# A change to a kernel

A Trainium2 kernel in Tile for eight cores. Each change is traced through the code before it is run; then its result is given, and at the end why.

## The inputs

From the reference program:

~~~python
D_MODEL = 1024
BATCH = 1
SEQ = 512
DEPTH = 1
MIX_WIDTH = D_MODEL
DA_HEADS = 4
DA_QK_DIM = 64
DA_V_DIM = 2 * DA_QK_DIM
DA_WIDTH = DA_HEADS * DA_V_DIM
RET_HEADS = 4
RET_QK_DIM = 64
RET_V_DIM = 2 * RET_QK_DIM
RET_WIDTH = RET_HEADS * RET_V_DIM
Q_BLOCK = 128
RET_CHUNK = 128
EPS = 1e-6
DA_Q_COLS = DA_HEADS * 2 * DA_QK_DIM
DA_K_COLS = DA_HEADS * 2 * DA_QK_DIM
DA_V_COLS = DA_WIDTH
DA_G_COLS = DA_WIDTH
RET_Q_COLS = RET_HEADS * RET_QK_DIM
RET_K_COLS = RET_HEADS * RET_QK_DIM
RET_V_COLS = RET_WIDTH
RET_G_COLS = RET_WIDTH
IN_WIDTH = DA_Q_COLS + DA_K_COLS + DA_V_COLS + DA_G_COLS + RET_Q_COLS + RET_K_COLS + RET_V_COLS + RET_G_COLS
CONV_WIDTH = D_MODEL
CONV_K = 3
N_Q_HEADS = 16
N_KV_HEADS = 4
HEAD_DIM = 64
ATTN_WIDTH = N_Q_HEADS * HEAD_DIM
KV_WIDTH = N_KV_HEADS * HEAD_DIM
WINDOW = 128
BLOCK = 128
N_BRANCHES = 2
NEG_INF = -1e30
IN_COLS = sum(IN_SIZES)
SPLIT_POINTS = tuple(int(c) for c in np.cumsum(IN_SIZES)[:-1])
def setup_float32(seed=0):
    out = dict(first_inputs(seed))
    for name, value in second_inputs(seed + 1).items():
        if name != "x":
            out[name + "_2"] = value
    return out
def setup_float32(seed=0):
    import zlib
    import numpy as np
    out = dict(_drawn_inputs(seed))
    spreads = {}
    factors = {'norm_w': 3.102,
     'q_norm_w': 8.0,
     'k_norm_w': 8.0,
     'lambda_q1': 64.0,
     'lambda_q2': 3.71,
     'lambda_k2': 5.695,
     'subln_w': 8.0,
     'q_norm_g_2': 39.417,
     'k_norm_g_2': 33.595,
     'sinks_2': 64.0,
     'gate_b_2': 64.0,
     'norm_g_2': 3.589}
    for name, (base, spread) in spreads.items():
        noise = np.random.default_rng([zlib.crc32(name.encode()), seed]).standard_normal(out[name].shape)
        drawn = base * np.exp(spread * noise) if base else spread * noise
        out[name] = __import__('jax').numpy.asarray(drawn.astype(out[name].dtype))
    for name, factor in factors.items():
        out[name] = (out[name] * factor).astype(out[name].dtype)
    return out
def setup_inputs():
    return {k: jnp.asarray(v).astype(jnp.bfloat16) for k, v in setup_float32(0).items()}
~~~

## The kernel

This version passes the check below. Parts that the changes do not touch are left out, as marked.

~~~python
import math
import numpy as np
from concourse import bass, mybir
from concourse.masks import make_identity
A = mybir.AluOpType
AF = mybir.ActivationFunctionType
AX = mybir.AxisListType
BF = mybir.dt.bfloat16
# ... lines 9 to 19 stand in the diff
    return {
        "conv_w_2": (None, None, ALL),
        "gate_b_2": (None, ALL),
        "sinks_2": (None, ALL),
        "ret_decay_fwd": (None, HEAD),
# ... lines 25 to 31 stand in the diff
    nc = tc.nc
    out = outs[0][0]
    pe, dve, act, pool_e, sp = nc.tensor, nc.vector, nc.scalar, nc.gpsimd, nc.sync
    def after(inst, trig):
        tc.add_manual_dep(
            inst.ins,
            trig.ins.name,
            mybir.DependencyInfo(mybir.DependencyClass.Sync, mybir.DependencyReason.DATA),
            reason="load yields the DMA queues to the exchange",
        )
    with tc.sbuf_pool(name="sb", bufs=1) as sb, tc.sbuf_pool(name="wk", bufs=2) as wk, tc.psum_pool(
        name="ps", bufs=6
    ) as pp, tc.psum_pool(name="pl", bufs=2) as pl:
        ph1_cm = tc.sbuf_pool(name="ph1", bufs=1)
        ph1, ph2 = ph1_cm.__enter__(), None
        def T(shape, dt, name):
            if name in KEEP:
                return sb.tile(shape, dt, name=name)
            return (ph2 if ph2 is not None else ph1).tile(shape, dt, name=name)
        def PS(shape, dt=F32, name="ps"):
            return pp.tile(shape, dt, name=name, tag="ps")
        def PL(shape, dt=F32, name="pl"):
            return pl.tile(shape, dt, name=name, tag="pl")
        def s64(ap):
            return ap.rearrange("p (s f) -> p s f", s=8)
# ... lines 57 to 75 stand in the diff
        slope_d = nc.inline_tensor(slopes, name="alibi_slopes")
        pid = sp.partition_id()
        hp = pid // 2
        w1 = T([128, 8, 576], BF, "w1")
        slope = T([128, 1], F32, "slope")
        def load1(lo, n, off):
            sp.dma_start(out=w1[:, :, lo : lo + n], in_=wv[:, :, bass.ds(off, n)])
# ... lines 83 to 93 stand in the diff
        wov = ins["w_out"][0].rearrange("(k p) c -> p k c", p=128)
        for k in range(0, 8, 2):
            sp.dma_start(out=wo[:, k : k + 2], in_=wov[:, k : k + 2])
        w2 = T([128, 8, 1152], BF, "w2")
        w2v = ins["w_in_2"][0].rearrange("(k p) c -> p k c", p=128)
        def load2(lo, n, off):
            return sp.dma_start(out=w2[:, :, lo : lo + n], in_=w2v[:, :, bass.ds(off, n)])
# ... lines 101 to 106 stand in the diff
        make_identity(nc, idb[:])
        rel_i = T([128, 896], I32, "rel_i")
        pool_e.iota(rel_i[:], [[1, 896]], base=-384, channel_multiplier=-1)
        def heat(n):
            p = PS([128, 512], name="heat")
            for _ in range(n):
                pe.matmul(p[:], warm[:, 0:128], warm[:], start=True, stop=True)
        heat(6)
        cf = T([128, 128], F32, "cf")
        dve.memset(cf[:], 1.0)
        ones_r = T([128, 128], F32R, "ones_r")
        dve.tensor_copy(ones_r[:], cf[:])
        epsw_r = T([128, 128], F32R, "epsw_r")
        dve.tensor_scalar(epsw_r[:], cf[:], 1e-6, None, A.mult)
        o1024_b = T([128, 128], BF, "o1024_b")
        dve.memset(o1024_b[:], 1.0 / 1024)
        o128_b = T([128, 128], BF, "o128_b")
        dve.memset(o128_b[:], 1.0 / 128)
        blk_r = T([128, 128], F32R, "blk_r")
        dve.memset(cf[0:64, 64:128], 0.0)
        dve.memset(cf[64:128, 0:64], 0.0)
        dve.tensor_scalar(blk_r[:], cf[:], 1.0 / 64, None, A.mult)
        eps = T([128, 1], F32, "eps")
        dve.memset(eps[:], 1e-6)
        ln8 = T([128, 1], F32, "ln8")
# ... lines 132 to 176 stand in the diff
        diag = T([128, 4, 128], F32R, "diag")
        dve.tensor_tensor(
            diag[:],
            idb[:].unsqueeze(1).to_broadcast([128, 4, 128]),
# ... lines 181 to 210 stand in the diff
        act.activation(rq[:], lnq[:], AF.Exp, scale=-0.5)
        lnv = T([128, 512], F32, "lnv")
        act.activation(lnv[:], Vb[:], AF.Ln)
        lnc = T([128, 4], F32, "lnc")
        act.activation(lnc[:], vbar[:], AF.Ln)
        rsb = T([128, 512], F32, "rsb")
        act.activation(rsb[:], lnv[:], AF.Exp, scale=-0.5)
        rsc = T([128, 4], F32, "rsc")
        act.activation(rsc[:], lnc[:], AF.Exp, scale=-0.5)
        act.preload_act_table_set(EXPTANH)
        qT = T([64, 512], F32R, "qT")
        kT = T([64, 512], F32R, "kT")
# ... lines 223 to 247 stand in the diff
        mx = T([128, 4], F32, "mx")
        ri = T([128, 4], F32, "ri")
        def da_scores(i):
            S = PS([128, 512], name="S")
            pe.matmul(S[:], nids[:], Bt[:, 384 - 128 * i : 896 - 128 * i], start=True, stop=False)
            pe.matmul(S[:], qT[:, i * 128 : (i + 1) * 128], kT[:], start=False, stop=True)
            dve.tensor_reduce(mx[:, i : i + 1], S[:], AX.X, A.max, negate=True)
            P = T([128, 512], BF, f"P{i}")
            act.activation(P[:], S[:], AF.Exp, bias=mx[:, i : i + 1], accum_out=sm[:, i : i + 1])
            return P
        def da_norm(i):
            dve.reciprocal(ri[:, i : i + 1], sm[:, i : i + 1])
            dg = T([128, 128], BF, f"dg{i}")
            dve.tensor_scalar(dg[:], idb[:], ri[:, i : i + 1], None, A.mult)
            return dg
        def da_t(i, P, dg):
            PT = PS([128, 4, 128], name="PT")
            for kt in range(4):
                pe.matmul(PT[:, kt], P[:, kt * 128 : (kt + 1) * 128], dg[:], start=True, stop=True)
            PTs = T([128, 4, 128], BF, f"PTs{i}")
            act.copy(PTs[:], PT[:])
            return PTs
        def da_pv(i, PTs):
            for kt in range(4):
                pe.matmul(
# ... lines 273 to 293 stand in the diff
            pe.matmul(RS[:], rkT[:, kt * 128 : (kt + 1) * 128], rqT[:], start=True, stop=True)
            Sm = T([128, 512], BF, f"Sm{kt}")
            dve.scalar_tensor_tensor(
# ... lines 297 to 373 stand in the diff
        dve.tensor_copy(col2[:], pcol2[:])
        lp = T([64, 2], F32, "lp")
        dve.tensor_tensor(lp[:, 0:1], col2[0:64, 20:21], col2[0:64, 21:22], A.mult)
        dve.tensor_tensor(lp[:, 1:2], col2[0:64, 22:23], col2[0:64, 23:24], A.mult)
        onesf = T([64, 128], F32, "onesf")
        dve.memset(onesf[:], 1.0)
        lps = PS([128, 2], name="lps")
        pe.matmul(lps[:], onesf[:], lp[:], start=True, stop=True)
        le = T([128, 2], F32, "le")
        act.activation(le[:], lps[:], AF.Exp)
        sub8 = T([128, 1], F32, "sub8")
        dve.tensor_scalar(sub8[:], col2[:, 16:17], 0.8, None, A.mult)
        nlam = T([128, 1], F32, "nlam")
        dve.scalar_tensor_tensor(nlam[:], le[:, 1:2], -0.2, le[:, 0:1], A.add, A.subtract)
        q2w = T([128, 1], F32, "q2w")
        dve.tensor_scalar(q2w[:], col2[:, 18:19], 0.125, None, A.mult)
# ... lines 390 to 415 stand in the diff
                x1[dt // 4][:, dt % 4],
# ... lines 417 to 430 stand in the diff
        m2 = PS([128, 64], name="m2")
        for a in range(2):
            act.activation(xs[:, 4 * a : 4 * a + 4], x1[a][:], AF.Square)
            dve.tensor_tensor(
                xg[:, a],
                x1[a][:],
                col2[:, 8 + 4 * a : 12 + 4 * a].unsqueeze(2).to_broadcast([128, 4, 64]),
                A.mult,
# ... lines 439 to 462 stand in the diff
                for a in range(2)
            ]
            for a in range(2):
# ... lines 466 to 491 stand in the diff
            v = ins[nm][0].rearrange("(k p) c -> p k c", p=128)
            for k in range(0, 8, 2):
                sp.dma_start(out=wt[:, k : k + 2], in_=v[:, k : k + 2])
# ... lines 495 to 507 stand in the diff
            half(p, lo, 0)
# ... lines 509 to 515 stand in the diff
            act.activation(sqq[0:n], p[0:n], AF.Square)
            return sqq
        def norm_r(sqq, n):
            mm = PS([128, 512], name="mm")
            pe.matmul(mm[0:n], blk_r[0:n, 0:n], sqq[0:n], start=True, stop=True)
            lnn = wk.tile([128, 512], F32, name="lnn")
            act.activation(lnn[0:n], mm[0:n], AF.Ln, bias=eps[0:n])
            rr = wk.tile([128, 512], F32, name="rr")
            act.activation(rr[0:n], lnn[0:n], AF.Exp, scale=-0.5)
            return rr
        half(qp, 0, 1)
        sqa = norm_sq(qp, 128)
        half(kvp, 128, 1)
        sqb = norm_sq(kvp, 64)
        half(cp, 256, 1)
        rr = norm_r(sqa, 128)
        rk = norm_r(sqb, 64)
        act.preload_act_table_set(EXPTANH)
        v2T = T([64, 512], BF, "v2T")
        dve.tensor_copy(v2T[:], kvp[64:128])
        q2T = T([128, 512], F32R, "q2T")
        k2T = T([128, 512], F32R, "k2T")
        dve.scalar_tensor_tensor(q2T[:], qp[:], q2w[:], rr[:], A.mult, A.mult)
        dve.scalar_tensor_tensor(k2T[0:64], kvp[0:64], col2[0:64, 19:20], rk[0:64], A.mult, A.mult)
        dve.tensor_copy(k2T[64:128], k2T[0:64])
        csb = T([128, 512], F32, "csb")
        act.copy(csb[:], cp[:])
        half(vp, 384, 1)
# ... lines 544 to 550 stand in the diff
        sm2 = T([128, 2, 4], F32, "sm2")
        es = T([128, 2, 4], F32, "es")
        ri2 = T([128, 2, 4], F32, "ri2")
        P2 = {}
        for pr in range(2):
            for hh in range(2):
                hs = slice(hh * 64, hh * 64 + 64)
                S = PS([128, 2, 256], name="S2")
                pe.matmul(
                    S[:].rearrange("p a b -> p (a b)"),
                    idb[:],
                    (msk0 if pr == 0 else msk)[:].rearrange("p a b c -> p (a b c)"),
                    start=True,
                    stop=False,
                    skip_group_check=True,
                )
                for j in range(2):
                    i = 2 * pr + j
                    lo = 128 if i == 0 else 0
                    pe.matmul(
                        S[:, j, lo:256],
                        q2T[hs, i * 128 : (i + 1) * 128],
                        k2T[hs, (i - 1) * 128 + lo : (i + 1) * 128],
                        start=False,
                        stop=j == 1,
                        skip_group_check=True,
                    )
                mm_ = wk.tile([128, 2], F32, name="mm_")
                dve.tensor_reduce(mm_[:], S[:], AX.X, A.max)
                nms = nm_[:, hh, 2 * pr : 2 * pr + 2]
                dve.tensor_scalar(nms, mm_[:], hdf[:, 2 + hh : 3 + hh], -1.0, A.max, A.mult)
                for j in range(2):
                    i = 2 * pr + j
                    Pt = T([128, 256], BF, f"P2_{hh}_{i}")
                    act.activation(
                        Pt[:], S[:, j], AF.Exp, bias=nm_[:, hh, i : i + 1], accum_out=sm2[:, hh, i : i + 1]
                    )
                    P2[hh, i] = Pt
        for hh in range(2):
            act.activation(es[:, hh], nm_[:, hh], AF.Exp, bias=hdf[:, 2 + hh : 3 + hh])
        sza = T([128, 512], F32, "sza")
        dve.scalar_tensor_tensor(sza[:], tza[:], 1.0, zap[:], A.add, A.mult)
        pv2 = PS([128, 4, 64], BF, "pv2")
        for t in range(4):
            pe.transpose(pv2[:, t], v2T[:, t * 128 : (t + 1) * 128], idb[0:64, 0:64])
        v2 = T([128, 4, 64], BF, "v2")
        dve.tensor_copy(v2[:], pv2[:])
        dve.tensor_tensor(sm2[:], sm2[:], es[:], A.add)
        dve.reciprocal(ri2[:], sm2[:])
        dg2 = T([128, 2, 4, 128], BF, "dg2")
        for hh in range(2):
            for i in range(4):
                dve.tensor_scalar(dg2[:, hh, i], idb[:], ri2[:, hh, i : i + 1], None, A.mult)
        pay3a = T([128, 8, 3, 64], BF, "pay3a")
        pay3b = T([128, 8, 64], BF, "pay3b")
        for gi in range(2):
            gp2 = proj(896 + 128 * gi)
            tg = wk.tile([128, 512], F32, name="tg")
            act.activation(tg[:], gp2[:], AF.Tanh, scale=0.5, bias=gbh[:, gi : gi + 1])
            dve.tensor_scalar(pay3a[:, :, 1 + gi, :], s64(tg[:]), 0.5, 0.5, A.mult, A.add)
        yc = PS([128, 512], name="yc")
        for j in range(3):
            pe.matmul(yc[:], dcw[:, j], cv[:, j : j + 512], start=j == 0, stop=j == 2)
        o2 = PL([128, 512])
        PT2s = {}
        for hh in range(2):
            for pr in range(2):
                PT = PS([128, 2, 2, 128], name="PT2")
                for j in range(2):
                    i = 2 * pr + j
                    for kt in range(2):
                        pe.matmul(
                            PT[:, j, kt],
                            P2[hh, i][:, kt * 128 : (kt + 1) * 128],
# ... lines 625 to 629 left out
                (act.copy if pr else dve.tensor_copy)(PTs[:], PT[:])
                PT2s[hh, pr] = PTs
        zp = PS([128, 512], name="zp")
        half(zp, 640, 0)
# ... lines 634 to 645 left out
        half(zp, 640, 1)
        dve.scalar_tensor_tensor(pay3a[:, :, 0, :], s64(o2[:]), 0.5, s64(sza[:]), A.mult, A.mult)
        ycs = T([128, 512], F32, "ycs")
        act.copy(ycs[:], yc[:])
        tz = T([128, 512], F32, "tz")
        act.activation(tz[:], zp[:], AF.Tanh, scale=0.5)
        sz = T([128, 512], F32, "sz")
        dve.scalar_tensor_tensor(sz[:], tz[:], 1.0, zp[:], A.add, A.mult)
        dve.scalar_tensor_tensor(sz[:], sz[:], 0.5, ycs[:], A.mult, A.mult)
        bp = proj(512)
        dve.tensor_tensor(pay3b[:], s64(bp[:]), s64(sz[:]), A.mult)
        rc3a = T([128, 8, 3, 64], BF, "rc3a")
        rc3b = T([128, 8, 64], BF, "rc3b")
        with tc.collective(replica_groups=G8, shared_outs=[rc3a[:], rc3b[:]], sems=2) as cc:
            s3a, s3b = cc.sems
            inca = cc.remote_dma_broadcast_einops(
                rc3a[:].rearrange("p r a f -> p r (a f)"),
                pay3a[:].rearrange("p s a f -> p s (a f)"),
                remote_sem=s3a,
                rearrange="R p S f -> S p R f",
            )
            incb = cc.remote_dma_broadcast_einops(
                rc3b[:], pay3b[:], remote_sem=s3b, rearrange="R p S f -> S p R f"
            )
            cc.wait_inc(s3a, inca, acquire=[rc3a[:]])
            cc.wait_inc(s3b, incb, acquire=[rc3b[:]])
        fo = [PL([128, 256]), PL([128, 256])]
        for q in range(2):
            for hf in range(2):
                for j in range(2):
                    pe.matmul(
                        fo[q][hf * 64 : hf * 64 + 64, j * 128 : (j + 1) * 128],
                        x1b[:, q * 4 + hf * 2 + j],
                        idb[:],
                        start=j == 0,
                        stop=False,
                        skip_group_check=True,
                    )
        mb = T([128, 4, 2, 64], F32, "mb")
        ma = T([128, 4, 2, 64], F32, "ma")
# ... lines 686 to 710 stand in the diff
                for hf in range(2):
                    lo = q * 512 + hf * 256
                    pe.matmul(
                        fo[q][hf * 64 : hf * 64 + 64],
                        mT[:, e],
                        wo2[:, e, lo : lo + 256],
                        start=False,
                        stop=e == 7,
                        skip_group_check=True,
                    )
            (act.copy if q else dve.tensor_copy)(fsb[q][:], fo[q][:])
        fin = [T([128, 8, 256], BF, "fin0"), T([128, 8, 256], BF, "fin1")]
        with tc.collective(replica_groups=G8, shared_outs=[f[:] for f in fin], sems=2) as cc:
            s4 = cc.sems
            inc = [
                cc.remote_dma_broadcast_einops(
                    fin[a][:], fsb[a][:], remote_sem=s4[a], repeat="R p f -> S p R f"
# ... lines 728 to 730 left out
            for a in range(2):
                cc.wait_inc(s4[a], inc[a], acquire=[fin[a][:]])
        ov = out.rearrange("(r j) (q h f) -> q h j r f", j=64, h=2, q=2)
        for q in range(2):
            sp.dma_start(out=ov[q, 0], in_=fin[q][0:64])
            act.dma_start(out=ov[q, 1], in_=fin[q][64:128])
        ph2_cm.__exit__(None, None, None)
~~~

## The check

Each version is built for the chip and then run in the instruction-level simulator with its race detector on. The run must end, and the outputs must be finite and agree with the reference within bounds. A version can fail by a data race, a semaphore race, a deadlock, NaN or inf, wrong values, a read of memory that it has not written, or a refusal by the build. The simulator fills memory that was never written with NaN and refuses most reads of bytes that still belong to an earlier tile. Tile gives a tile its slot at its first write; tiles of one tag take their slots in the order in which the code first writes them, while other ready work may be reordered; a deadlock over slots is found when the kernel is built.

## Change 1, to the kernel above

~~~diff
--- before.py
+++ after.py
@@ -9,11 +9,12 @@
 F32 = mybir.dt.float32
 F32R = mybir.dt.float32r
 I32 = mybir.dt.int32
+ET = mybir.EngineType
 ALL = ("core_a", "core_b", "hbm")
 HEAD = ("core_a", "core_b")
 KEEP = set(
     """idb blk_r eps hdf col2 stg2 hd wo w2 rcva rcvb u us ul ur ug mixT xs xg x1b l2 r2 xn xalla xallb rc3a rc3b
-    pay3a pay3b paya payb o1024_b o128_b lnh sub8 q2w gbh nlam x_own msk msk0 dcw warm le lp onesf""".split()
+    pay3a pay3b paya payb payg rcvg un o1024_b o128_b lnh sub8 q2w gbh nlam x_own msk msk0 dcw warm le lp onesf""".split()
 )
 G8 = [list(range(8))]
 def input_shard_spec():
@@ -25,7 +26,6 @@
         "ret_decay_bwd": (None, HEAD),
     }
 def kernel(tc, ins, outs):
-    ET = mybir.EngineType
     with tc.manual_schedule(engines={ET.PE, ET.Activation, ET.DVE, ET.SP}):
         body(tc, ins, outs)
 def body(tc, ins, outs):
@@ -57,19 +57,16 @@
         LNEXP, EXPTANH = "natural_log_exp_and_others", "exp_and_others"
         xv = ins["x"][0].rearrange("(t p) d -> p t d", p=128)
         wv = ins["w_in"][0].rearrange("(k p) c -> p k c", p=128)
-        stg = T([32, 128], BF, "stg")
-        dve.memset(stg[:], 0.0)
+        stg = T([8, 128], BF, "stg")
+        stgq = T([1, 128], BF, "stgq")
         x_nat = T([128, 4, 1024], BF, "x_nat")
         for j in range(4):
             js = slice(j * 256, (j + 1) * 256)
             sp.dma_start(out=x_nat[:, :, js], in_=xv[:, :, js])
+            if j == 0:
+                sp.dma_start(out=stg[0:8, :], in_=ins["norm_w"][0].rearrange("(k p) -> k p", p=128))
         hd = T([128, 4], BF, "hd")
         act.preload_act_table_set(LNEXP)
-        act.dma_start(out=stg[0:8, :], in_=ins["norm_w"][0].rearrange("(k p) -> k p", p=128))
-        act.dma_start(out=stg[8:9, 0:64], in_=ins["q_norm_w"][:, :])
-        act.dma_start(out=stg[8:9, 64:128], in_=ins["k_norm_w"][:, :])
-        act.dma_start(out=hd[:, 0:1], in_=ins["ret_decay_fwd"][0].partition_broadcast(128))
-        act.dma_start(out=hd[:, 1:2], in_=ins["ret_decay_bwd"][0].partition_broadcast(128))
         slopes = np.zeros((8, 128, 1), np.float32)
         for c in range(8):
             slopes[c] = -(2.0 ** (-2.0 * (c // 2 + 1)))
@@ -83,11 +80,15 @@
         load1(0, 64, pid * 64)
         load1(64, 64, pid * 64 + 512)
         sp.dma_start(out=slope[:], in_=slope_d[bass.ds(pid, 1)].rearrange("o p f -> (o p) f"))
+        sp.dma_start(out=hd[:, 0:1], in_=ins["ret_decay_fwd"][0].partition_broadcast(128))
+        sp.dma_start(out=hd[:, 1:2], in_=ins["ret_decay_bwd"][0].partition_broadcast(128))
+        sp.dma_start(out=stgq[0:1, 0:64], in_=ins["q_norm_w"][:, :])
+        sp.dma_start(out=stgq[0:1, 64:128], in_=ins["k_norm_w"][:, :])
         load1(128, 128, hp * 128 + 1024)
         load1(256, 64, pid * 64 + 2560)
-        load1(448, 128, pid * 128 + (pid // 4) * 1024 + 1536)
         load1(320, 64, hp * 64 + 2048)
         load1(384, 64, hp * 64 + 2304)
+        load1(448, 128, pid * 128 + (pid // 4) * 1024 + 1536)
         x_own = T([64, 1024], BF, "x_own")
         sp.dma_start(out=x_own[:], in_=ins["x"][0, bass.ds(pid * 64, 64), :])
         wo = T([128, 8, 1024], BF, "wo")
@@ -101,6 +102,25 @@
         load2(0, 128, pid * 128 + 4096)
         load2(128, 64, hp * 64 + 5120)
         load2(192, 64, hp * 64 + 5376)
+        load2(256, 128, pid * 128 + 2048)
+        smalls = [
+            (8, 16, 0, 128, ins["norm_g_2"][0].rearrange("(k p) -> k p", p=128)),
+            (16, 17, 0, 128, ins["subln_w"][:, :]),
+            (18, 19, 0, 64, ins["q_norm_g_2"][:, :]),
+            (18, 19, 64, 128, ins["q_norm_g_2"][:, :]),
+            (19, 20, 0, 64, ins["k_norm_g_2"][:, :]),
+            (20, 21, 0, 64, ins["lambda_q1"][:, :]),
+            (21, 22, 0, 64, ins["lambda_k1"][:, :]),
+            (22, 23, 0, 64, ins["lambda_q2"][:, :]),
+            (23, 24, 0, 64, ins["lambda_k2"][:, :]),
+            (24, 27, 0, 128, ins["conv_w_2"][0]),
+            (27, 29, 0, 128, ins["gate_b_2"][0].rearrange("(k p) -> k p", p=128)),
+        ]
+        stg2 = T([32, 128], BF, "stg2")
+        pool_e.memset(stg2[:], 0.0)
+        for a, b, lo, hi, src in smalls:
+            sp.dma_start(out=stg2[a:b, lo:hi], in_=src)
+        sp.dma_start(out=hd[:, 2:4], in_=ins["sinks_2"][0].partition_broadcast(128))
         warm = T([128, 512], BF, "warm")
         dve.memset(warm[:], 0.0)
         idb = T([128, 128], BF, "idb")
@@ -132,45 +152,60 @@
         dve.memset(ln8[:], math.log(0.125))
         lnh = T([128, 1], F32, "lnh")
         dve.memset(lnh[:], math.log(0.5))
+        Bt = T([128, 896], F32R, "Bt")
+        act.activation(Bt[:], rel_i[:], AF.Abs)
         xTr = T([128, 8, 512], F32R, "xTr")
         xTb = T([128, 8, 512], BF, "xTb")
+        w1r = T([128, 8, 128], F32R, "w1r")
         ssq = T([128, 2, 4], F32, "ssq")
-        pcol = PS([128, 32], BF, "pcol")
-        col = T([128, 32], F32, "col")
+        pcol = PS([128, 8], BF, "pcol")
+        col = T([128, 8], F32, "col")
         nw = col[:, 0:8]
-        for k in range(8):
+        hdf = T([128, 4], F32, "hdf")
+        ab = T([128, 2], F32, "ab")
+        lg = T([128, 2], F32, "lg")
+        nlg = T([128, 1], F32, "nlg")
+        qkw = T([128, 1], F32, "qkw")
+        qk = PL([128, 512])
+        def squares(c):
+            for t in range(4):
+                sqd = wk.tile([128, 512], BF, name="sqd")
+                act.activation(
+                    sqd[:], x_nat[:, t, c * 512 : c * 512 + 512], AF.Square, accum_out=ssq[:, c, t : t + 1]
+                )
+        def qkmm(k):
+            pe.matmul(qk[:], w1r[:, k], xTr[:, k], start=k == 0, stop=k == 7)
+        def transp(k):
             pt = PS([128, 4, 128], BF, "pt")
             for t in range(4):
                 pe.transpose(pt[:, t], x_nat[:, t, k * 128 : (k + 1) * 128], idb[:])
             if k == 0:
-                pe.transpose(pcol[:], stg[:], idb[0:32, 0:32])
+                pe.transpose(pcol[:], stg[:], idb[0:8, 0:8])
                 dve.tensor_copy(col[:], pcol[:])
-            if k in (6, 7):
+            if k == 7:
+                squares(1)
                 act.mul(xTr[:, k], pt[:].rearrange("p t f -> p (t f)"), nw[:, k : k + 1])
+                act.activation(ab[:], hd[:, 0:2], AF.Abs)
+                act.activation(ab[:], ab[:], AF.Exp, scale=-1.0)
+                act.activation(ab[:], ab[:], AF.Ln, bias=1.0)
             else:
                 dve.tensor_scalar(
                     xTr[:, k], pt[:].rearrange("p t f -> p (t f)"), nw[:, k : k + 1], None, A.mult
                 )
             pool_e.tensor_copy(xTb[:, k], xTr[:, k])
-            if k in (3, 7):
-                for t in range(4):
-                    sqd = wk.tile([128, 512], BF, name="sqd")
-                    act.activation(
-                        sqd[:],
-                        x_nat[:, t, (k // 4) * 512 : (k // 4) * 512 + 512],
-                        AF.Square,
-                        accum_out=ssq[:, k // 4, t : t + 1],
-                    )
-        qkw = T([128, 1], F32, "qkw")
-        dve.tensor_scalar(qkw[0:64], col[0:64, 8:9], 0.125, None, A.mult)
-        dve.tensor_copy(qkw[64:128], col[64:128, 8:9])
-        w1r = T([128, 8, 128], F32R, "w1r")
-        for a in range(2):
-            dve.tensor_copy(w1r[:, :, a * 64 : a * 64 + 64], w1[:, :, a * 64 : a * 64 + 64])
-        hdf = T([128, 4], F32, "hdf")
-        dve.tensor_copy(hdf[:, 0:2], hd[:, 0:2])
-        nids = T([128, 128], F32R, "nids")
-        dve.tensor_scalar(nids[:], idb[:], slope[:], None, A.mult)
+            if k in (3, 4):
+                a = slice((k - 3) * 64, (k - 3) * 64 + 64)
+                dve.tensor_copy(w1r[:, :, a], w1[:, :, a])
+        squares(0)
+        with tc.manual_schedule(engines={ET.Pool}):
+            for k in range(8):
+                transp(k)
+                if k in (0, 1, 2, 3, 4):
+                    heat(1)
+        pq = PS([128, 2], BF, "pq")
+        pe.transpose(pq[:, 0:1], stgq[:], idb[0:1, 0:1])
+        for k in range(8):
+            qkmm(k)
         vbar = T([128, 4], F32, "vbar")
         dve.tensor_tensor(vbar[:], ssq[:, 0], ssq[:, 1], A.add)
         dve.tensor_scalar(vbar[:], vbar[:], 1.0 / 1024, 1e-6, A.mult, A.add)
@@ -181,30 +216,40 @@
             vbar[:].unsqueeze(2).to_broadcast([128, 4, 128]),
             A.mult,
         )
+        dve.tensor_scalar(qkw[0:64], pq[0:64, 0:1], 0.125, None, A.mult)
+        dve.tensor_copy(qkw[64:128], pq[64:128, 0:1])
+        nids = T([128, 128], F32R, "nids")
+        dve.tensor_scalar(nids[:], idb[:], slope[:], None, A.mult)
+        dve.tensor_copy(hdf[:, 0:2], hd[:, 0:2])
+        dve.scalar_tensor_tensor(lg[:], hdf[:, 0:2], 0.0, ab[:], A.min, A.subtract)
+        dve.tensor_scalar(nlg[:], lg[:, 1:2], -1.0, None, A.mult)
+        ra = T([128, 896], F32, "ra")
+        rb = T([128, 896], F32, "rb")
+        pool_e.tensor_scalar(ra[:], rel_i[:], lg[:, 0:1], None, A.mult)
+        pool_e.tensor_scalar(rb[:], rel_i[:], nlg[:], None, A.mult)
+        pool_e.tensor_tensor(rb[:], ra[:], rb[:], A.min)
         diag2 = diag[:].rearrange("p t f -> p (t f)")
-        qk = PL([128, 512])
-        for k in range(8):
-            pe.matmul(qk[:], w1r[:, k], xTr[:, k], start=k == 0, stop=k == 7)
-        ms = PS([128, 512], name="ms")
-        pe.matmul(ms[:], epsw_r[:], diag2, start=True, stop=False)
-        Vb = PS([128, 512], name="Vb")
-        pe.matmul(Vb[:], ones_r[:], diag2, start=True, stop=True)
-        ab = T([128, 2], F32, "ab")
-        act.activation(ab[:], hdf[:, 0:2], AF.Abs)
-        act.activation(ab[:], ab[:], AF.Exp, scale=-1.0)
-        act.activation(ab[:], ab[:], AF.Ln, bias=1.0)
-        lg = T([128, 2], F32, "lg")
-        dve.scalar_tensor_tensor(lg[:], hdf[:, 0:2], 0.0, ab[:], A.min, A.subtract)
-        nlg = T([128, 1], F32, "nlg")
-        dve.tensor_scalar(nlg[:], lg[:, 1:2], -1.0, None, A.mult)
-        rb = T([128, 896], F32, "rb")
-        dve.tensor_scalar(rb[:], rel_i[:], nlg[:], None, A.mult)
-        dve.scalar_tensor_tensor(rb[:], rel_i[:], lg[:, 0:1], rb[:], A.mult, A.min)
-        Bt = T([128, 896], F32R, "Bt")
-        act.activation(Bt[:], rel_i[:], AF.Abs)
         sq = T([128, 512], F32R, "sq")
         act.activation(sq[:], qk[:], AF.Square)
+        ms = PS([128, 512], name="ms")
+        Vb = PS([128, 512], name="Vb")
+        V = T([128, 4, 256], BF, "V")
+        pvs = [PS([128, 2, 192], name="pv") for _ in range(2)]
+        def v_mm(t):
+            for k in range(8):
+                pe.matmul(
+                    pvs[t // 2][:, t % 2],
+                    xTb[:, k, t * 128 : (t + 1) * 128],
+                    w1[:, k, 128:320],
+                    start=k == 0,
+                    stop=k == 7,
+                )
+        v_mm(0)
+        pe.matmul(ms[:], epsw_r[:], diag2, start=True, stop=False)
         pe.matmul(ms[:], blk_r[:], sq[:], start=False, stop=True)
+        pe.matmul(Vb[:], ones_r[:], diag2, start=True, stop=True)
+        for t in range(1, 4):
+            v_mm(t)
         lnq = T([128, 512], F32, "lnq")
         act.activation(lnq[:], ms[:], AF.Ln)
         rq = T([128, 512], F32, "rq")
@@ -223,25 +268,18 @@
         dve.scalar_tensor_tensor(kT[:], qk[64:128], qkw[64:128], rq[64:128], A.mult, A.mult)
         for lo, hi in ((0, 128), (128, 512)):
             dve.scalar_tensor_tensor(qT[:, lo:hi], qk[0:64, lo:hi], qkw[0:64], rq[0:64, lo:hi], A.mult, A.mult)
-        V = T([128, 4, 256], BF, "V")
-        for t in range(4):
-            ts = slice(t * 128, (t + 1) * 128)
-            pv = PS([128, 192], name="pv")
-            for k in range(8):
-                pe.matmul(pv[:], xTb[:, k, ts], w1[:, k, 128:320], start=k == 0, stop=k == 7)
-            act.mul(V[:, t, 0:128], pv[:, 0:128], rsc[:, t : t + 1])
-            act.mul(
-                V[:, t, 128:256].rearrange("p (a b) -> p a b", a=2),
-                pv[:, 128:192].unsqueeze(1).to_broadcast([128, 2, 64]),
-                rsc[:, t : t + 1],
-            )
-        gp = PS([128, 512], name="gp")
-        for k in range(8):
-            pe.matmul(gp[:], w1[:, k, 448:576], xTb[:, k], start=k == 0, stop=k == 7)
-        gs = T([128, 512], F32, "gs")
-        dve.tensor_tensor(gs[:], gp[:], rsb[:], A.mult)
-        th = T([128, 512], F32, "th")
-        paya = T([128, 8, 2, 64], BF, "paya")
+        def v_evac(t, on_act):
+            pv = pvs[t // 2][:, t % 2]
+            dst = V[:, t, 128:256].rearrange("p (a b) -> p a b", a=2)
+            src = pv[:, 128:192].unsqueeze(1).to_broadcast([128, 2, 64])
+            if on_act:
+                act.mul(V[:, t, 0:128], pv[:, 0:128], rsc[:, t : t + 1])
+                act.mul(dst, src, rsc[:, t : t + 1])
+            else:
+                dve.tensor_scalar(V[:, t, 0:128], pv[:, 0:128], rsc[:, t : t + 1], None, A.mult)
+                dve.tensor_scalar(dst, src, rsc[:, t : t + 1], None, A.mult)
+        paya = T([128, 8, 64], BF, "paya")
+        payg = T([128, 8, 64], BF, "payg")
         payb = T([128, 8, 64], BF, "payb")
         oT = PL([128, 512])
         sm = T([128, 4], F32, "sm")
@@ -273,21 +311,22 @@
                     oT[:, i * 128 : (i + 1) * 128], V[:, kt, 0:128], PTs[:, kt], start=kt == 0, stop=kt == 3
                 )
         P0 = da_scores(0)
-        act.activation(th[:], gs[:], AF.Tanh, scale=0.5)
         P1 = da_scores(1)
         rqk = PS([128, 512], name="rqk")
         for k in range(8):
             pe.matmul(rqk[:], w1[:, k, 320:448], xTb[:, k], start=k == 0, stop=k == 7)
+        dg0 = da_norm(0)
+        PT0 = da_t(0, P0, dg0)
+        dg1 = da_norm(1)
+        rqT = T([64, 512], BF, "rqT")
+        rkT = T([64, 512], BF, "rkT")
+        act.copy(rkT[:], rqk[64:128])
+        dve.tensor_tensor(rqT[:], rqk[0:64], rsb[0:64], A.mult)
+        P2 = da_scores(2)
+        P3 = da_scores(3)
         W = T([128, 896], F32, "W")
         act.activation(W[:], rb[:], AF.Exp, bias=ln8[:])
-        rqT = T([64, 512], BF, "rqT")
-        rkT = T([64, 512], BF, "rkT")
-        dve.tensor_tensor(rqT[:], rqk[0:64], rsb[0:64], A.mult)
-        act.copy(rkT[:], rqk[64:128])
-        P2 = da_scores(2)
-        P3 = da_scores(3)
-        pool_e.tensor_tensor(th[:], th[:], gs[:], A.mult)
-        pool_e.tensor_tensor(paya[:, :, 1, :], s64(th[:]), s64(gs[:]), A.add)
+        PT1 = da_t(1, P1, dg1)
         rs_t = []
         def ret_s(kt):
             RS = PS([128, 512], name="RS")
@@ -297,77 +336,35 @@
                 Sm[:], RS[:], rsc[:, kt : kt + 1], W[:, 384 - 128 * kt : 896 - 128 * kt], A.mult, A.mult
             )
             rs_t.append(Sm)
-        dg0 = da_norm(0)
-        dg1 = da_norm(1)
-        PT0 = da_t(0, P0, dg0)
-        PT1 = da_t(1, P1, dg1)
         ret_s(0)
         ret_s(1)
         dg2 = da_norm(2)
+        dg3 = da_norm(3)
+        for t in range(4):
+            v_evac(t, t >= 2)
+        gp = PS([128, 512], name="gp")
+        for k in range(8):
+            pe.matmul(gp[:], w1[:, k, 448:576], xTb[:, k], start=k == 0, stop=k == 7)
+        ret_s(2)
+        ret_s(3)
         PT2 = da_t(2, P2, dg2)
-        ret_s(2)
-        dg3 = da_norm(3)
         PT3 = da_t(3, P3, dg3)
-        da_pv(0, PT0)
-        da_pv(1, PT1)
-        ret_s(3)
-        da_pv(2, PT2)
-        da_pv(3, PT3)
+        for i in range(4):
+            da_pv(i, (PT0, PT1, PT2, PT3)[i])
+        gs = T([128, 8, 64], F32, "gs")
+        th = T([128, 8, 64], F32, "th")
+        for a in range(2):
+            h = slice(4 * a, 4 * a + 4)
+            dve.tensor_tensor(gs[:, h], s64(gp[:])[:, h], s64(rsb[:])[:, h], A.mult)
+            act.activation(th[:, h], gs[:, h], AF.Tanh, scale=0.5)
+        for a in range(2):
+            h = slice(4 * a, 4 * a + 4)
+            dve.scalar_tensor_tensor(payg[:, h], th[:, h], 1.0, gs[:, h], A.add, A.mult)
+        act.copy(payb[:], s64(oT[:]))
         rO = PS([128, 512], name="rO")
         for kt in range(4):
             pe.matmul(rO[:], V[:, kt, 128:256], rs_t[kt][:], start=kt == 0, stop=kt == 3)
-        act.copy(payb[:], s64(oT[:]))
-        dve.tensor_copy(paya[:, :, 0, :], s64(rO[:]))
-        act.preload_act_table_set(LNEXP)
-        rcva = T([128, 8, 2, 64], BF, "rcva")
-        rcvb = T([128, 8, 64], BF, "rcvb")
-        with tc.collective(replica_groups=G8, shared_outs=[rcva[:], rcvb[:]], sems=2) as cc:
-            s1a, s1b = cc.sems
-            inca = cc.remote_dma_broadcast_einops(
-                rcva[:].rearrange("p r a f -> p r (a f)"),
-                paya[:].rearrange("p s a f -> p s (a f)"),
-                remote_sem=s1a,
-                rearrange="R p S f -> S p R f",
-            )
-            incb = cc.remote_dma_broadcast_einops(
-                rcvb[:], payb[:], remote_sem=s1b, rearrange="R p S f -> S p R f"
-            )
-            cc.wait_inc(s1a, inca, acquire=[rcva[:]])
-            cc.wait_inc(s1b, incb, acquire=[rcvb[:]])
-            trig1 = cc.last_trigger
-        after(load2(256, 128, pid * 128 + 2048), trig1)
-        load2(384, 128, pid * 128)
-        load2(768, 128, pid * 128 + 5632)
-        load2(896, 128, pid * 256 + 6656)
-        smalls = [
-            (8, 16, 0, 128, ins["norm_g_2"][0].rearrange("(k p) -> k p", p=128)),
-            (16, 17, 0, 128, ins["subln_w"][:, :]),
-            (18, 19, 0, 64, ins["q_norm_g_2"][:, :]),
-            (18, 19, 64, 128, ins["q_norm_g_2"][:, :]),
-            (19, 20, 0, 64, ins["k_norm_g_2"][:, :]),
-            (20, 21, 0, 64, ins["lambda_q1"][:, :]),
-            (21, 22, 0, 64, ins["lambda_k1"][:, :]),
-            (22, 23, 0, 64, ins["lambda_q2"][:, :]),
-            (23, 24, 0, 64, ins["lambda_k2"][:, :]),
-            (24, 27, 0, 128, ins["conv_w_2"][0]),
-            (27, 29, 0, 128, ins["gate_b_2"][0].rearrange("(k p) -> k p", p=128)),
-        ]
-        stg2 = T([32, 128], BF, "stg2")
-        pool_e.memset(stg2[:], 0.0)
-        for a, b, lo, hi, src in smalls:
-            pool_e.dma_start(out=stg2[a:b, lo:hi], in_=src)
-        pool_e.dma_start(out=hd[:, 2:4], in_=ins["sinks_2"][0].partition_broadcast(128))
-        heat(8)
-        x1 = [PL([128, 4, 64]), PL([128, 4, 64])]
-        for dt in range(8):
-            pe.matmul(
-                x1[dt // 4][:, dt % 4],
-                x_own[:, dt * 128 : (dt + 1) * 128],
-                idb[0:64, 0:64],
-                start=dt % 4 == 0,
-                stop=False,
-                skip_group_check=True,
-            )
+        act.copy(paya[:], s64(rO[:]))
         pcol2 = PS([128, 32], BF, "pcol2")
         pe.transpose(pcol2[:], stg2[:], idb[0:32, 0:32])
         col2 = T([128, 32], F32, "col2")
@@ -390,26 +387,55 @@
         gbh = T([128, 2], F32, "gbh")
         dve.tensor_scalar(gbh[:], col2[:, 27:29], 0.5, None, A.mult)
         dve.tensor_copy(hdf[:, 2:4], hd[:, 2:4])
+        act.preload_act_table_set(LNEXP)
+        rcva = T([128, 8, 64], BF, "rcva")
+        rcvb = T([128, 8, 64], BF, "rcvb")
+        rcvg = T([128, 8, 64], BF, "rcvg")
+        pairs = [(rcvg, payg), (rcvb, payb), (rcva, paya)]
+        with tc.collective(replica_groups=G8, shared_outs=[r[:] for r, _ in pairs], sems=3) as cc:
+            s1 = cc.sems
+            inc = [
+                cc.remote_dma_broadcast_einops(r[:], p[:], remote_sem=sm_, rearrange="R p S f -> S p R f")
+                for (r, p), sm_ in zip(pairs, s1)
+            ]
+            for (r, _), sm_, n in zip(pairs, s1, inc):
+                cc.wait_inc(sm_, n, acquire=[r[:]])
+            trig1 = cc.last_trigger
+        after(load2(384, 128, pid * 128), trig1)
+        load2(768, 128, pid * 128 + 5632)
+        load2(896, 256, pid * 256 + 6656)
+        load2(640, 128, pid * 128 + 3072)
+        x1 = [PL([128, 4, 64]), PL([128, 4, 64])]
+        for dt in range(8):
+            pe.matmul(
+                x1[dt // 4][:, dt % 4],
+                x_own[:, dt * 128 : (dt + 1) * 128],
+                idb[0:64, 0:64],
+                start=dt % 4 == 0,
+                stop=False,
+                skip_group_check=True,
+            )
+        heat(6)
         u = T([128, 8, 64], BF, "u")
         us = T([128, 8, 64], BF, "us")
-        ug = T([128, 8, 64], F32, "ug")
         ul = T([128, 8, 64], F32, "ul")
         ur = T([128, 8, 64], F32, "ur")
         mixT = T([128, 8, 64], BF, "mixT")
         um = PS([128, 8, 64], name="um")
-        dve.tensor_copy(u[0:64, 4:8], rcva[0:64, 0::2, 0, :])
-        dve.tensor_copy(u[64:128, 4:8], rcva[64:128, 1::2, 0, :])
         dve.scalar_tensor_tensor(u[:, 0:4], rcvb[:, 1::2], nlam[:], rcvb[:, 0::2], A.mult, A.add)
+        dve.tensor_copy(u[0:64, 4:8], rcva[0:64, 0::2])
+        dve.tensor_copy(u[64:128, 4:8], rcva[64:128, 1::2])
+        un = T([128, 8, 64], F32, "un")
         R, D = slice(4, 8), slice(0, 4)
-        for h in (R, D):
+        for h in (D, R):
             act.activation(us[:, h], u[:, h], AF.Square)
             pe.matmul(um[:, h], o128_b[:], us[:, h], start=True, stop=True)
-        dve.tensor_tensor(ug[:, R], u[:, R], rcva[:, R, 1, :], A.mult)
-        dve.scalar_tensor_tensor(ug[:, D], u[:, D], sub8[:], rcva[:, D, 1, :], A.mult, A.mult)
-        for h in (R, D):
+        dve.scalar_tensor_tensor(un[:, D], u[:, D], sub8[:], rcvg[:, D], A.mult, A.mult)
+        dve.tensor_tensor(un[:, R], u[:, R], rcvg[:, R], A.mult)
+        for h in (D, R):
             act.activation(ul[:, h], um[:, h], AF.Ln, bias=eps[:])
             act.activation(ur[:, h], ul[:, h], AF.Exp, scale=-0.5, bias=lnh[:])
-            dve.tensor_tensor(mixT[:, h], ug[:, h], ur[:, h], A.mult)
+            dve.tensor_tensor(mixT[:, h], un[:, h], ur[:, h], A.mult)
         heat(4)
         def x1mm(dt, e):
             pe.matmul(
@@ -417,14 +443,14 @@
                 wo[:, e, dt * 128 : (dt + 1) * 128],
                 mixT[:, e],
                 start=False,
-                stop=e == 3,
+                stop=e == 7,
                 skip_group_check=True,
             )
-        for e in (4, 5, 6, 7):
+        for e in range(4):
             for dt in range(8):
                 x1mm(dt, e)
         for dt in range(8):
-            for e in range(4):
+            for e in range(4, 8):
                 x1mm(dt, e)
         xs = T([128, 8, 64], BF, "xs")
         xg = T([128, 2, 4, 64], F32, "xg")
@@ -439,24 +465,25 @@
             )
             for dt in range(4 * a, 4 * a + 4):
                 pe.matmul(m2[:], o1024_b[:], xs[:, dt], start=dt == 0, stop=dt == 7)
-        heat(14)
+        heat(8)
         l2 = T([128, 64], F32, "l2")
         act.activation(l2[:], m2[:], AF.Ln, bias=eps[:])
         r2 = T([128, 64], F32, "r2")
         act.activation(r2[:], l2[:], AF.Exp, scale=-0.5)
-        xn = T([128, 2, 4, 64], BF, "xn")
-        for a in range(2):
-            dve.tensor_tensor(xn[:, a], xg[:, a], r2[:].unsqueeze(1).to_broadcast([128, 4, 64]), A.mult)
+        xn = T([128, 8, 64], BF, "xn")
+        xg8 = xg[:].rearrange("p a b f -> p (a b) f")
+        for a, b in ((0, 2), (2, 8)):
+            dve.tensor_tensor(xn[:, a:b], xg8[:, a:b], r2[:].unsqueeze(1).to_broadcast([128, b - a, 64]), A.mult)
         x1b = T([128, 8, 64], BF, "x1b")
         for a in range(2):
             act.copy(x1b[:, 4 * a : 4 * a + 4], x1[a][:])
-        xall = [T([128, 8, 256], BF, "xalla"), T([128, 8, 256], BF, "xallb")]
+        xall = [T([128, 8, 128], BF, "xalla"), T([128, 8, 384], BF, "xallb")]
         with tc.collective(replica_groups=G8, shared_outs=[xall[0][:], xall[1][:]], sems=2) as cc:
             s2 = cc.sems
             inc = [
                 cc.remote_dma_broadcast_einops(
                     xall[a][:],
-                    xn[:, a].rearrange("p a b -> p (a b)"),
+                    xn[:, 2 * a : 2 + 6 * a].rearrange("p a b -> p (a b)"),
                     remote_sem=s2[a],
                     repeat="R p f -> S p R f",
                 )
@@ -466,26 +493,25 @@
                 cc.wait_inc(s2[a], inc[a], acquire=[xall[a][:]])
             trig2 = cc.last_trigger
         msk = T([128, 2, 2, 128], BF, "msk")
-        pool_e.memset(msk[:], 0.0)
         msk0 = T([128, 2, 2, 128], BF, "msk0")
-        for j in range(2):
-            pool_e.affine_select(
-                msk[:, j, 0], msk[:, j, 0], [[1, 128]], A.is_gt, -1e30, base=0, channel_multiplier=-1
-            )
-            pool_e.affine_select(
-                msk[:, j, 1], msk[:, j, 1], [[-1, 128]], A.is_ge, -1e30, base=0, channel_multiplier=1
-            )
-        pool_e.tensor_copy(msk0[:], msk[:])
-        pool_e.memset(msk0[:, 0, 0], -1e30)
+        with tc.issue_after(trig1.ins):
+            pool_e.memset(msk[:], 0.0)
+            for j in range(2):
+                pool_e.affine_select(
+                    msk[:, j, 0], msk[:, j, 0], [[1, 128]], A.is_gt, -1e30, base=0, channel_multiplier=-1
+                )
+                pool_e.affine_select(
+                    msk[:, j, 1], msk[:, j, 1], [[-1, 128]], A.is_ge, -1e30, base=0, channel_multiplier=1
+                )
+            pool_e.tensor_copy(msk0[:], msk[:])
+            pool_e.memset(msk0[:, 0, 0], -1e30)
         dcw = T([128, 3, 128], BF, "dcw")
         for j in range(3):
             dve.tensor_scalar(dcw[:, j], idb[:], col2[:, 24 + j : 25 + j], None, A.mult)
         ph1_cm.__exit__(None, None, None)
         ph2_cm = tc.sbuf_pool(name="ph2", bufs=1, reuse_waits="tile")
         ph2 = ph2_cm.__enter__()
-        after(load2(1024, 128, pid * 256 + 6784), trig2)
-        load2(640, 128, pid * 128 + 3072)
-        load2(512, 128, pid * 128 + 1024)
+        after(load2(512, 128, pid * 128 + 1024), trig2)
         tails = []
         for nm in ("w_attn_out_2", "w_conv_out_2", "w_out_2"):
             wt = T([128, 8, 1024], BF, nm)
@@ -495,13 +521,10 @@
             tails.append(wt)
         wa, wc, wo2 = tails
         def half(p, lo, a):
-            for k in range(4 * a, 4 * a + 4):
+            for k in range(2 * a, 2 + 6 * a):
+                o = (k - 2 * a) * 64
                 pe.matmul(
-                    s64(p[:]),
-                    w2[:, k, lo : lo + 128],
-                    xall[a][:, :, (k % 4) * 64 : (k % 4 + 1) * 64],
-                    start=k == 0,
-                    stop=k == 7,
+                    s64(p[:]), w2[:, k, lo : lo + 128], xall[a][:, :, o : o + 64], start=k == 0, stop=k == 7
                 )
         def proj(lo):
             p = PS([128, 512], name=f"pr{lo}")
@@ -509,7 +532,8 @@
             half(p, lo, 1)
             return p
         qp, kvp, cp, vp = PL([128, 512]), PS([128, 512]), PS([128, 512]), PS([128, 512])
-        for p, lo in ((qp, 0), (kvp, 128), (cp, 256), (vp, 384)):
+        zap = PS([128, 512], name="zap")
+        for p, lo in ((qp, 0), (kvp, 128), (cp, 256), (vp, 384), (zap, 768)):
             half(p, lo, 0)
         def norm_sq(p, n):
             sqq = wk.tile([128, 512], F32R, name="sqq")
@@ -544,7 +568,7 @@
         cv = T([128, 514], BF, "cv")
         dve.memset(cv[:, 0:2], 0.0)
         dve.tensor_tensor(cv[:, 2:514], vp[:], csb[:], A.mult)
-        zap = proj(768)
+        half(zap, 768, 1)
         tza = T([128, 512], F32, "tza")
         act.activation(tza[:], zap[:], AF.Tanh, scale=0.5)
         nm_ = T([128, 2, 4], F32, "nm_")
@@ -686,25 +710,24 @@
         mT = T([128, 8, 64], BF, "mT")
         mT4 = mT[:].rearrange("p (a b) f -> p a b f", b=2)
         def tproj(w, slot, a):
-            p = PS([128, 2, 2, 64], name="tp")
-            for dt in range(4):
+            p = PS([128, 2, 64], name="tp")
+            for dt in range(2):
                 for e in range(8):
                     pe.matmul(
-                        p[:, dt // 2, dt % 2],
-                        w[:, e, (4 * a + dt) * 128 : (4 * a + dt + 1) * 128],
+                        p[:, dt],
+                        w[:, e, (2 * a + dt) * 128 : (2 * a + dt + 1) * 128],
                         rc3a[:, e, 0] if slot == 0 else rc3b[:, e],
                         start=e == 0,
                         stop=e == 7,
                     )
             return p
-        for a in range(2):
+        for a in range(4):
             yb = tproj(wa, 0, a)
-            dve.tensor_tensor(mb[:, 2 * a : 2 * a + 2], yb[:], rc3a[:, 4 + 2 * a : 6 + 2 * a, 1:3, :], A.mult)
-        for a in range(2):
+            dve.tensor_tensor(mb[:, a], yb[:], rc3a[:, 4 + a, 1:3, :], A.mult)
+        for a in range(4):
             ya = tproj(wc, 1, a)
-            sl = slice(2 * a, 2 * a + 2)
-            dve.tensor_tensor(ma[:, sl], ya[:], rc3a[:, sl, 1:3, :], A.mult)
-            dve.tensor_tensor(mT4[:, sl], ma[:, sl], mb[:, sl], A.add)
+            dve.tensor_tensor(ma[:, a], ya[:], rc3a[:, a, 1:3, :], A.mult)
+            dve.tensor_tensor(mT4[:, a], ma[:, a], mb[:, a], A.add)
         fsb = [T([128, 256], BF, "fsb0"), T([128, 256], BF, "fsb1")]
         for q in range(2):
             for e in range(8):
~~~

### Trace

1. Hunks in order.
   - `ET` becomes global and KEEP gains `payg rcvg un`.
   - `stg` shrinks to [8,128] without its memset, `stgq` [1,128] is new, and small loads move from ACT to SP.
   - The 448 column load of `w1` moves last. `smalls`, `stg2` and `load2(256..)` move early.
   - The transpose loop is recast with `squares`, `transp` and `qkmm` under a nested `manual_schedule` for Pool. `pcol` is [128,8] and `pq` [128,2] is new.
   - `ra`/`rb` move to Pool. `pvs` is two PSUM tiles [128,2,192]. V evacuation is split between DVE and ACT.
   - The attention order changes, the gate goes into `payg`, and exchange 1 has three semaphores.
   - `u`/`un` order and `x1mm` order change. `xall` is split 128/384, `half` follows it, and `zap` is allocated earlier.
   - Masks sit under `issue_after`. `tproj` works on two blocks at a time.

2. Does the missing memset of `stg` leave unwritten bytes? `stg[0:8, :]` is written whole by one DMA and `pe.transpose(pcol[:], stg[:], idb[0:8, 0:8])` reads only those eight rows. `col` is now 8 wide and its remaining user, `nw = col[:, 0:8]`, covers exactly that. `stgq` is filled by 0:64 and 64:128.

3. `pe.transpose(pq[:, 0:1], stgq[:], idb[0:1, 0:1])` has one 2-byte output element. The Trainium skill's PSUM page says an odd count zeroes the half-word behind it; that is column 1 of `pq`, inside the tile and never read. `qkw` reads `pq[0:64, 0:1]` and `pq[64:128, 0:1]` on DVE, both written. Column 0 starts the word, so it lands where it is addressed.

4. `stg2`: the Pool memset of all 32 rows precedes the SP DMAs in code, and Tile orders the overlapping writes. Rows 0 to 7, 17 and 29 to 31, and the half rows, hold zero. All sources are bf16 as before, so no cast reaches an SP queue. `hd[:, 0:2]` is written before `act.activation(ab[:], hd[:, 0:2], AF.Abs)`, and columns 2:4 before the `hdf[:, 2:4]` copy.

5. The transpose loop by hand. k=0: `pt`, `pcol`, `col`, then `xTr[:,0]` on DVE. k=3 casts `w1r[:, :, 0:64]` and k=4 `64:128`, both of whose `load1` calls stand earlier. k=7: `squares(1)`, then ACT scales, then the `ab` chain in the natural-log/exp set. `qkmm` runs k=0..7 after the loop, so `w1r` and all `xTr` are written under their names. `ssq` gets c=0 before and c=1 at k=7, before `vbar`. What the nested Pool scope does to the outer scope is not printed; data dependencies are tracked either way.

6. Pool arithmetic: `ra = rel_i*lg0`, `rb = rel_i*nlg`, `rb = min(ra, rb)`. All operands are SBUF, which GpSimd may touch; the last is in place element by element. It is the same value as the old two DVE lines. `W` reads `rb` later on ACT with exp loaded.

7. PSUM accumulation in `pvs`: 2*192*4 = 1536 bytes, one bank. `v_mm(0)` closes at k=7, then `ms` and `Vb` use other banks, then `v_mm(1)` starts in the same bank. `first_mm` clears bits, not data, per the Trainium skill, so t=0 sums stay. t=0 and 1 are evacuated by DVE from `pvs[0]`, t=2 and 3 by ACT from `pvs[1]`: different banks.

8. Can the six `ps` slots deadlock, since `pvs` is held until `v_evac`? After `ms` and `Vb` are read by ACT, four slots remain: S0, S1, `rqk`, PT0. S2 takes S0's slot after the P0 exp, S3 takes S1's. PT1 takes the slot of `rqk` or PT0: ACT order is P0, P1, PTs0, `rkT`, P2, P3, W, PTs1, and DVE order is reduce 0, 1, `dg0`, `dg1`, `rqT`, reduce 2, 3. Each waits only on earlier work. RS0 and RS1 follow, freed by `Sm`, with W done on ACT earlier. `v_evac` then frees two. `gp` holds one until `gs`; RS2, RS3, PT2, PT3 use five others. A strict modulo rotation would make `rqk` wait on `pvs[0]`, but slots come from a free pool, so that question closes.

9. `pl`: `qk` and `oT` hold both slots; `x1` first writes after `payb` has read `oT` and `qT` has read `qk`. In phase 2, kvp, cp, vp, `zap` plus two `mm` make six; S2 tiles follow as kvp, cp and `mm` free. `zap` is held until `sza`, leaving five for the S2 tiles.

10. Gate: `payg = (th+1)*gs` equals the old `th*gs + gs`. Tanh runs before `preload_act_table_set(LNEXP)`, and `le`'s Exp as well. Receive: `rcvg[:, D]`, `rcvg[:, R]` replace slot 1 of `rcva`, indexed by sender as before. The three pairs each have their own semaphore and `wait_inc` with its own acquire; the receive tiles are in KEEP, bufs=1, so no other tile held those bytes.

11. `x1mm`: e=0..3 first needs `mixT[:, D]`, which is now computed first; e=4..7 closes with `stop=e == 7`. The bank's start remains on the identity matmul at dt%4==0. All eight e are added once for every dt.

12. `half`: a=0 gives k=0,1, o=0,64, inside `xalla` width 128; a=1 gives k=2..7, o=0..320, inside 384. `xn[:, 0:2]` and `xn[:, 2:8]` are sent, matching widths 128 and 384. The `xn` writes (0,2) and (2,8) cover all eight. `w2` columns: 896 width 256 from pid*256+6656 equals the two old loads; 256, 384, 512, 640 and 768 are all still loaded before use.

13. `tproj`: a=0 covers dt 0,1, a=3 covers 6,7; `mb[:, a]` and `rc3a[:, 4 + a, 1:3, :]` are [128,2,64], the old mapping split in two. `mT4[:, a]` fills e=0..7. `zap` receives both halves before `tza`.

14. Lifetime and space: `un` replaces `ug` in KEEP, and pay/rcv totals are unchanged. `ra` adds 3584 bytes to ph1. Rough sum: ph1 about 105000, KEEP about 80000, wk about 18500, so 203500 of about 212,800; ph2 opens only after ph1 closes, and its printed tiles are unchanged. Masks are KEEP, so delaying them behind `trig1` leaves their bytes alone.

15. Forecast: no fault survives. The riskiest new holding is `pvs` across the scores, closed by four rotating slots whose releases precede each need. The remaining uncertainty is the nested Pool scope and the one-column transpose. A pass is expected.

Verdict before the run: it passes the check (chance of passing: 80 in 100).

### Result

The version was refused by the build.

~~~text
AssertionError: tensor_tensor on nc.gpsimd: min with in0 dt.float32, in1 dt.float32 and out dt.float32 has no Pool-engine datapath: with a floating-point out the Pool engine runs only pow, or add, subtract and mult on floating-point inputs (neuron-cc: NCC_IBIR766 "the Pool engine only supports pow/add/subtract/mult for float TensorTensor", or NCC_IXCG966 / NCC_IXCG083 when in0 is a 32- or 64-bit integer); use nc.vector.tensor_tensor
~~~

## Trying a fix

The message refuses a `tensor_tensor` on `nc.gpsimd` whose op is min and whose in0, in1 and out are all float32. NCC_IBIR766 leaves Pool only pow, add, subtract and mult there; NCC_IXCG966 and NCC_IXCG083 concern integer in0. Change 1 adds `pool_e.tensor_tensor(rb[:], ra[:], rb[:], A.min)`, with `ra` and `rb` both F32 [128, 896]. Step 6 of the trace checked memory and values, not whether Pool has this op. The min must run where it exists. VectorE can take it in place; both inputs start at partition 0, and the two Pool multiplies of `rel_i` stay. Casting to integers would alter the values. The other printed `pool_e` lines hold no further `tensor_tensor`; the two removed ones, for `th` and `paya`, were mult and add.

~~~diff
--- before.py
+++ after.py
@@ -228,5 +228,5 @@
         pool_e.tensor_scalar(ra[:], rel_i[:], lg[:, 0:1], None, A.mult)
         pool_e.tensor_scalar(rb[:], rel_i[:], nlg[:], None, A.mult)
-        pool_e.tensor_tensor(rb[:], ra[:], rb[:], A.min)
+        dve.tensor_tensor(rb[:], ra[:], rb[:], A.min)
         diag2 = diag[:].rearrange("p t f -> p (t f)")
         sq = T([128, 512], F32R, "sq")
~~~

VectorE takes the float minimum, and Tile makes it wait for both Pool products. Those products need `lg` and `nlg`, which precede the minimum in VectorE's order, so no cycle forms. No tile or byte is added. The refusal stopped the build early, so a fault in the nested Pool schedule, the new exchange or the space total may still be hidden; the slot count of six in the scores closes. A pass is likelier than not. Chance of passing: 80 in 100.

The patched version passed the check.

The build now accepts the kernel and the check passes, so the refusal hid no second fault that the check reports; the patched version was not run on a chip. The patch cures the fault. It gives up the minimum's place on Pool, so VectorE now waits there for both products. The removed fused multiply and minimum on `dve` would also do: it needs only Pool's `rb` product and no `ra`.

## Why change 1 failed

The deciding rule comes from the builder's message: for a `tensor_tensor` with a floating-point out, the Pool engine runs only pow, or add, subtract and mult on floating-point inputs. Before the change the minimum was protected by its engine, for it stood in `dve.scalar_tensor_tensor(rb[:], rel_i[:], lg[:, 0:1], rb[:], A.mult, A.min)`. The change split that line in two and moved both parts to `pool_e`, together with the multiply of `rel_i` by `nlg`.

On a chip. The build refuses this version, so no program exists and nothing reaches a chip.

The trace in hindsight. Step 6 went wrong. It says "All operands are SBUF, which GpSimd may touch", so of Pool's limits only the memory was tested, and whether Pool has `min` for float32 tensors was assumed. Nothing in the printed kernel shows a Pool float `min` being accepted. Its statement that the value is the same as before holds, and the patched version keeps it. Step 15 inherits the miss: "no fault survives" does not hold, and its remaining uncertainties leave the Pool `min` out. The two it names, the nested Pool scope and the one-column transpose, gave no fault in the patched version's run.

Step 8 words a count loosely: RS2, RS3, PT2 and PT3, which "use five others", are four tiles with five slots left to them beside the one that `gp` holds.

Step 14 says `un` replaces `ug` in KEEP; the tile is replaced, but the printed set still lists the name `ug`. Neither point touches the refusal.

To carry over. When a change moves an elementwise instruction to the Pool engine, check the ALU operation against the dtypes as well as the memory: by the builder's message, a float tensor_tensor there takes only pow, add, subtract and mult, so `min` is refused.
